# A change to a kernel

A Trainium2 kernel in Tile for eight cores. Each change is traced through the code before it is run; then its result is given, and at the end why.

## The inputs

From the reference program:

~~~python
D_MODEL = 1024
BATCH = 1
SEQ = 512
DEPTH = 2
CHUNK = 64
Q_BLOCK = 128
N_BUCKETS = 32
MAX_DISTANCE = 128
EPS = 1e-6
A_HEADS = D_MODEL // 256
A_QK_DIM = 64
A_V_DIM = 2 * A_QK_DIM
A_WIDTH = A_HEADS * A_V_DIM
CONV_CH = D_MODEL // 2
CONV_WIDTH = 31
EVEN_IN = 3 * A_WIDTH + 2 * CONV_CH
GLA_HEADS = 4
GLA_KEY = D_MODEL // 2
GLA_VAL = D_MODEL
GLA_DK = GLA_KEY // GLA_HEADS
GLA_DV = GLA_VAL // GLA_HEADS
GATE_RANK = 16
GATE_TAU = 16.0
ODD_IN = 2 * GLA_KEY + 2 * GLA_VAL + GATE_RANK
PEER_HEADS = 8
N_KEYS = 128
N_EXPERTS = N_KEYS * N_KEYS
PEER_TOPK = 16
PEER_KEY_DIM = 256
PEER_HALF = PEER_KEY_DIM // 2
TOKEN_BLOCK = 128
kernel_name = "hybrid_diffattn_conformer_gla_peer"
_drawn_inputs = setup_float32
def setup_float32(seed: int = 0) -> dict:
    key = jax.random.key(0)
    ks = iter(jax.random.split(key, 32))
    f32 = jnp.float32
    n_even = (DEPTH + 1) // 2
    n_odd = DEPTH // 2
    def nrm(shape, scale):
        return jax.random.normal(next(ks), shape, f32) * scale
    def gain(shape):
        return 1.0 + nrm(shape, 0.02)
    return {
        "x": nrm((BATCH, SEQ, D_MODEL), 1.0),
        "rel_bias": nrm((N_BUCKETS, A_HEADS), 0.1),
        "ln_mix": gain((DEPTH, D_MODEL)),
        "ln_ffn": gain((DEPTH, D_MODEL)),
        "even_w_in": nrm((n_even, D_MODEL, EVEN_IN), D_MODEL ** -0.5),
        "lam_q1": nrm((n_even, A_QK_DIM), 0.1),
        "lam_k1": nrm((n_even, A_QK_DIM), 0.1),
        "lam_q2": nrm((n_even, A_QK_DIM), 0.1),
        "lam_k2": nrm((n_even, A_QK_DIM), 0.1),
        "subln_g": gain((n_even, A_V_DIM)),
        "conv_w": nrm((n_even, CONV_WIDTH, CONV_CH), CONV_WIDTH ** -0.5),
        "conv_b": nrm((n_even, CONV_CH), 0.02),
        "conv_ln_g": gain((n_even, CONV_CH)),
        "conv_ln_b": nrm((n_even, CONV_CH), 0.02),
        "even_w_out": nrm((n_even, A_WIDTH + CONV_CH, D_MODEL), (A_WIDTH + CONV_CH) ** -0.5),
        "odd_w_in": nrm((n_odd, D_MODEL, ODD_IN), D_MODEL ** -0.5),
        "w_gate2": nrm((n_odd, GATE_RANK, GLA_KEY), GATE_RANK ** -0.5),
        "b_gate2": nrm((n_odd, GLA_KEY), 0.1),
        "gla_norm_g": gain((n_odd, GLA_DV)),
        "odd_w_out": nrm((n_odd, GLA_VAL, D_MODEL), GLA_VAL ** -0.5),
        "peer_w_query": nrm((DEPTH, D_MODEL, PEER_HEADS * PEER_KEY_DIM), D_MODEL ** -0.5),
        "peer_sub_keys": nrm((DEPTH, PEER_HEADS, 2, N_KEYS, PEER_HALF), PEER_HALF ** -0.5),
        "peer_u": nrm((DEPTH, N_EXPERTS, D_MODEL), D_MODEL ** -0.5),
        "peer_v": nrm((DEPTH, N_EXPERTS, D_MODEL), 0.25),
        "ln_final": gain((D_MODEL,)),
    }
def setup_float32(seed=0):
    import zlib
    import numpy as np
    out = dict(_drawn_inputs(seed))
    spreads = {}
    factors = {'lam_q1': 63.302,
     'conv_ln_g': 2.825,
     'conv_ln_b': 3.035,
     'gla_norm_g': 14.551,
     'ln_final': 8.117,
     'ln_ffn': 3.034,
     'subln_g': 2.951}
    for name, (base, spread) in spreads.items():
        noise = np.random.default_rng([zlib.crc32(name.encode()), seed]).standard_normal(out[name].shape)
        drawn = base * np.exp(spread * noise) if base else spread * noise
        out[name] = __import__('jax').numpy.asarray(drawn.astype(out[name].dtype))
    for name, factor in factors.items():
        out[name] = (out[name] * factor).astype(out[name].dtype)
    return out
def setup_inputs():
    return {k: jnp.asarray(v).astype(jnp.bfloat16) for k, v in setup_float32(0).items()}
~~~

## The kernel

This version passes the check below. Parts that the changes do not touch are left out, as marked.

~~~python
import math
import numpy as np
from concourse import bass, mybir
F32 = mybir.dt.float32
F16 = mybir.dt.float16
BF16 = mybir.dt.bfloat16
I32 = mybir.dt.int32
ACT = mybir.ActivationFunctionType
OP = mybir.AluOpType
AX = mybir.AxisListType
RG = [list(range(8))]
C8 = ("core_a", "core_b", "hbm")
C4 = ("core_a", "core_b")
NG = 2
T = 512
GT = T // NG
D = 1024
EPS = 1e-6
def input_shard_spec():
    return {
        "rel_bias": (None, C4),
        "conv_w": (None, None, C8),
        "conv_b": (None, C8),
        "w_gate2": (None, None, C4),
        "b_gate2": (None, C4),
        "peer_w_query": (None, None, C8),
        "peer_sub_keys": (None, C8, None, None, None),
        "peer_u": (None, C8, None),
        "peer_v": (None, C8, None),
    }
def _bucket(rel):
    nb, me = 16, 8
    ret = np.where(rel > 0, nb, 0)
    n = np.abs(rel)
    nf = np.maximum(n, 1).astype(np.float32)
    large = me + (np.log(nf / np.float32(me)) / np.float32(math.log(16.0)) * np.float32(nb - me)).astype(np.int32)
    large = np.minimum(large, nb - 1)
    return ret + np.where(n < me, n, large)
class _Step:
    __slots__ = ("pe", "dve", "act", "lat", "at", "acq", "rel", "alt")
    def __init__(self, pe=0.0, dve=0.0, act=0.0, lat=0.0, at=0.0, acq=(), rel=(), alt=False):
        self.alt = alt
        self.pe, self.dve, self.act, self.lat, self.at = pe, dve, act, lat, at
        self.acq, self.rel = acq, rel
class _Stream:
    def __init__(self, gen, after=(), t0=0.0, prio=0.0):
        self.gen, self.t0, self.prio = gen, t0, prio
        self.after = [a if isinstance(a, tuple) else (a, 0.0) for a in after]
        self.started = self.done = False
        self.ready = 0.0
        self.cost = None
class _Clock(dict):
    def dma(self, nbytes):
        self["dma"] = max(self["dma"], self["now"] + 1.0) + max(nbytes / 345e3, 0.36)
        return self["dma"] + 1.0
# ... lines 56 to 64 left out
                s.started = True
                s.ready = max([s.t0] + [a.ready + lag for a, lag in s.after])
                s.cost = next(s.gen)
            c = s.cost
            start = max(s.ready, c.at)
            if any(len(banks[t]) < c.acq.count(t) for t in c.acq):
                continue
            for t in c.acq:
                start = max(start, sorted(banks[t])[c.acq.count(t) - 1])
            if c.alt:
                start = max(start, min(clk["dve"], clk["act"]))
            else:
                for r in ("pe", "dve", "act"):
                    if getattr(c, r):
                        start = max(start, clk[r])
                        break
            best.append((start, s))
        if not best:
            assert all(s.done for s in streams)
            return
        lo = min(b[0] for b in best)
        start, s = next(b for b in best if b[0] <= lo + 0.25)
        c = s.cost
        if c.alt:
            if max(clk["dve"], start) + c.dve <= max(clk["act"], start) + c.act:
                c.act = 0.0
            else:
                c.dve = 0.0
        t = clk["now"] = start
        if c.pe:
            t = clk["pe"] = max(t, clk["pe"]) + c.pe
        e = t
        for r in ("dve", "act"):
            w = getattr(c, r)
            if w:
                clk[r] = max(t, clk[r]) + w
                e = max(e, clk[r])
        s.ready = e + c.lat
        for t in c.acq:
            banks[t].remove(min(banks[t]))
        for t in c.rel:
            banks[t].append(e + 0.1)
        try:
            s.cost = next(s.gen)
        except StopIteration:
            s.done = True
C = _Step
def kernel(tc, ins, outs):
    nc = tc.nc
    V, S, P, G, SY = nc.vector, nc.scalar, nc.tensor, nc.gpsimd, nc.sync
    ET = mybir.EngineType
    clk = _Clock(pe=0.0, dve=0.0, act=0.0, dma=0.0, now=0.0)
    AT = {}
    pid = SY.partition_id()
    p64 = SY.snap(pid * 64)
    p128 = SY.snap(pid * 128)
    hd = SY.snap((pid // 2) * 128)
    from contextlib import ExitStack
    with ExitStack() as es:
        cst = es.enter_context(tc.tile_pool(name="cst", bufs=1))
        one = es.enter_context(tc.tile_pool(name="one", bufs=1))
        two = es.enter_context(tc.tile_pool(name="two", bufs=2))
        pmm = es.enter_context(tc.tile_pool(name="pmm", bufs=2, space=bass.MemoryType.PSUM))
        ptp = es.enter_context(tc.tile_pool(name="ptp", bufs=2, space=bass.MemoryType.PSUM))
        psm = es.enter_context(tc.tile_pool(name="psm", bufs=2, space=bass.MemoryType.PSUM))
        es.enter_context(tc.manual_schedule(engines={ET.PE, ET.Activation, ET.DVE, ET.SP}))
        def coll(out_ap, in_ap, stream, us, **kw):
            with tc.collective(replica_groups=RG, shared_outs=[out_ap], sems=1, stream=stream) as cc:
                (recv,) = cc.sems
                n = cc.remote_dma_broadcast_einops(out_ap, in_ap, remote_sem=recv, **kw)
                cc.wait_inc(recv, n, acquire=[out_ap])
            w = min(max(clk["dma"] - clk["now"], 0.6), 3.0 if clk["now"] > 55 else 2.2)
            clk["dma"] = max(clk["dma"], clk["now"] + 0.6) + us
            return clk["now"] + w + us + 0.4
        def bmm(ps):
            return pmm.tile([128, 512], F32, name="mm" + ps, tag="mm")
        def bsm(g, n):
            return psm.tile([128, 512], F32, name=f"c{n}{g}", tag=f"c{g}")
        def const(arr, dt, name, pool=cst, tag=None):
            t = pool.tile(list(arr.shape), dt, name=name, **({"tag": tag} if tag else {}))
            d = nc.inline_tensor(np.ascontiguousarray(arr), name=name + "_c")
            SY.dma_start(t[:], d[:])
            return t
        eye = np.eye(128, dtype=np.float32)
        GELU = "gelu_apprx_tanh_and_others"
        LNEXP = "natural_log_exp_and_others"
        S.preload_act_table_set(LNEXP)
        gp = [one.tile([n, 128], F16, name=f"gp{i}", tag=f"sq{i}") for i, n in enumerate((33, 43))]
        gpb = [t[:].bitcast(BF16) for t in gp]
        V.memset(gp[0][:], 0.0)
        cvw = ins["conv_w"][0]
        G.dma_start(gpb[0][16:31, :], cvw[0:30, :].rearrange("(k o) c -> k (o c)", o=2))
        G.dma_start(gpb[0][31:32, 0:64], cvw[30:31, :])
        G.dma_start(gpb[0][32:33, :].rearrange("r (i c) -> r i c", i=2), ins["conv_b"][0:1, :].unsqueeze(1).broadcast_to([1, 2, 64]))
        G.dma_start(gpb[0][0:16, :], ins["ln_mix"].rearrange("l (k p) -> (l k) p", p=128))
        x_nat = one.tile([128, 4, D], BF16, name="x_nat", tag="t8")
        xv = ins["x"][0].rearrange("(t p) d -> p t d", p=128)
        SY.dma_start(x_nat[:, 0, :], xv[:, 0, :])
        SY.dma_start(x_nat[:, 1, :], xv[:, 1, :])
        w_in = ins["even_w_in"][0].rearrange("(k p) c -> p k c", p=128)
        wa = one.tile([128, 8, 384], BF16, name="wa", tag="wab")
        id16 = const(eye.astype(np.float16), F16, "id16")
        grow = one.tile([128, D], BF16, name="grow", tag="utq")
        SY.dma_start(grow[:], ins["ln_mix"][0:1, :].broadcast_to([128, D]))
        oh = np.zeros((32, 640), np.float32)
        oh[_bucket(np.arange(640) - 511), np.arange(640)] = 1.0
        rb = cst.tile([32, 1], BF16, name="rb")
        SY.dma_start(wa[:, :, 0:64], w_in[:, :, bass.ds(p64, 64)])
        SY.dma_start(wa[:, :, 64:128], w_in[:, :, bass.ds(512 + p64, 64)])
        SY.dma_start(rb[:], ins["rel_bias"][:, :])
        oh_t = const(oh.astype(np.float16), F16, "oh", two, "ohB2")
        SY.dma_start(wa[:, :, 128:192], w_in[:, :, bass.ds(1536 + p64, 64)])
        SY.dma_start(wa[:, :, 192:256], w_in[:, :, bass.ds(2048 + p64, 64)])
        i2 = cst.tile([128, 128], F16, name="i2")
        i2d = nc.inline_tensor(np.tile(np.concatenate([np.eye(64), np.eye(64)], 0), (1, 2)).astype(np.float16), name="i2_c")
        SY.dma_start(i2[:], i2d[:])
        SY.dma_start(wa[:, :, 256:384], w_in[:, :, bass.ds(1024 + hd, 128)])
        xo = one.tile([32, 2, D], BF16, name="xo", tag="gr0")
        lamt = one.tile([128, 4, 64], BF16, name="lamt", tag="cen1")
        G.dma_start(gpb[1][0:16, :], ins["ln_ffn"].rearrange("l (k p) -> (l k) p", p=128))
        for r0, src, n in ((16, ins["ln_final"][:], 8), (24, ins["subln_g"][0], 1), (25, ins["gla_norm_g"][0], 2)):
            G.dma_start(gpb[1][r0:r0 + n, :], src.rearrange("(k p) -> k p", p=128))
        for n in ("conv_ln_g", "conv_ln_b"):
            r0 = 27 if n == "conv_ln_g" else 35
            G.dma_start(gpb[1][r0:r0 + 8, :].rearrange("r (i c) -> r i c", i=2),
                         ins[n][0].rearrange("(r c) -> r c", c=64).unsqueeze(1).broadcast_to([8, 2, 64]))
        for i, k in enumerate(["lam_q1", "lam_k1", "lam_q2", "lam_k2"]):
            G.dma_start(lamt[:, i, :], ins[k][0:1, :].broadcast_to([128, 64]))
        def loads_late():
            for g in range(NG):
                SY.dma_start(xo[:, g, :], ins["x"][0, bass.ds(SY.snap(pid * 32 + g * GT), 32), :])
        AT.update(x0=3.0, x1=3.8, x2=12.8, x3=12.8, rb=5.6, gp=8.5, bt=12.1, gp1=14.0, xo=18.0, lam=17.0)
        clk["dma"] = 12.0
        gn = cst.tile([128, 76], F32, name="gn")
        g_mix = [gn[:, 0:8], gn[:, 8:16]]
        gcw, cbf = gn[:, 16:32], gn[:, 32:33]
        g_ffn = [gn[:, 33:41], gn[:, 41:49]]
        g_fin = gn[:, 49:57]
        g_sub = gn[:, 57:58]
        g_gla = gn[:, 58:60]
        lngh = gn[:, 60:68]
        lnbh = gn[:, 68:76]
        idb = cst.tile([128, 128], BF16, name="idb")
        epst = cst.tile([128, 1], F32, name="epst")
        V.memset(epst[:], EPS)
        ones16 = cst.tile([128, 128], BF16, name="ones16")
        V.memset(ones16[:], 1.0)
        warm = one.tile([128, 256], BF16, name="warm", tag="gt")
        V.memset(warm[:], 0.0)
        onesc = cst.tile([128, 128], F16, name="onesc")
        V.memset(onesc[:], 1.0 / 1024.0)
        onescb = cst.tile([128, 128], BF16, name="onescb")
        V.memset(onescb[:], 1.0 / 1024.0)
        qT = one.tile([128, T], F16, name="qT", tag="qT")
        kT = one.tile([128, T], F16, name="kT", tag="kT")
        V.memset(qT[:], 0.0)
        V.memset(kT[:], 0.0)
        vv = one.tile([128, 4, 128], F16, name="vv", tag="vv")
        ub = one.tile([128, 544], F16, name="ub", tag="gt2")
        V.memset(ub[:], 0.0)
        wg2 = cst.tile([32, 128], BF16, name="wg2")
        V.memset(wg2[:], 0.0)
        za = one.tile([32, GT], F16, name="za")
        V.memset(za[:], 1.0)
        V.tensor_copy(idb[:], id16[:])
        nlam = cst.tile([128, 1], F32, name="nlam")
        bt = one.tile([128, 512], F16, name="bt", tag="gsh")
        diag = one.tile([128, 16, 128], BF16, name="diag", tag="sxy")
        hT = [one.tile([128, 8, GT], F16, name=f"hT{g}", tag=f"ag{g}") for g in range(NG)]
        XT = [one.tile([128, 8, 32], F32, name=f"XT{g}") for g in range(NG)]
        ST0 = one.tile([128, 128], F32, name="state0")
        STATE = [None]
        iota4 = cst.tile([128, 128, 4], F16, name="iota4")
        iotn = cst.tile([128, 128], I32, name="iotn")
        tri_t = cst.tile([128, 128], F16, name="tri")
        cind_t = cst.tile([128, 2], F16, name="cind")
        spread = cst.tile([16, 240], F16, name="spread")
        skT = one.tile([128, 2, 128], BF16, name="skT")
        WQ, VT, UT, WB, WO1 = [None], [None, None], [None], [None], [None]
        RA, XN, AG, RQ, JF, GR, CO, RV, RR = ([None] * NG for _ in range(9))
        def rsqrt(x, y, a, b, pool=False):
            if pool:
                yield C(lat=9 * (0.26 + x.shape[-1] / 800.0) + 0.1)
                G.tensor_scalar(y.bitcast(I32), x.bitcast(I32), -0.5, float(0x5F3759DF), OP.mult, OP.add)
                for _ in range(2):
                    G.tensor_tensor(b, y, x, OP.mult)
                    G.tensor_tensor(b, b, y, OP.mult)
                    G.tensor_scalar(b, b, -0.5, 1.5, OP.mult, OP.add)
                    G.tensor_tensor(y, b, y, OP.mult)
                return
            w = x.shape[-1] / 960.0
            st = C(dve=0.07 + w, lat=0.1)
            yield st
            V.tensor_scalar(y.bitcast(I32), x.bitcast(I32), -0.5, float(0x5F3759DF), OP.mult, OP.add)
            for _ in range(2):
                yield st
                V.tensor_tensor(b, y, x, OP.mult)
                yield st
                V.scalar_tensor_tensor(b, b, -0.5, y, OP.mult, OP.mult)
                yield st
                V.scalar_tensor_tensor(y, b, 1.5, y, OP.add, OP.mult)
        def spin(ps, n):
            for _ in range(n):
                P.matmul(ps, ones16[:], ones16[:], start=True, stop=True)
        def st_warm():
            yield C(pe=6.0, acq=("mm",))
            ps = bmm("w")
            for _ in range(26):
                P.matmul(ps[:, 0:256], ones16[:], warm[:], start=True, stop=True)
            yield C(rel=("mm",))
        ss0 = cst.tile([128, 4], F32, name="ss0")
        r0t = [cst.tile([128, 3, 2], F32, name=f"r0t{g}") for g in range(NG)]
        TAB = [LNEXP]
        def table(name):
            if TAB[0] != name:
                S.preload_act_table_set(name)
                TAB[0] = name
        def rsq_act(y, ps, scale):
            table(LNEXP)
            S.activation(y, ps, ACT.Ln, scale=scale, bias=epst[0:ps.shape[0], :])
            S.activation(y, y, ACT.Exp, scale=-0.5)
        def rsq(y, ps, scale, tiles, w, lat, rel):
            if TAB[0] == LNEXP:
                yield C(act=w, lat=lat, rel=rel)
                rsq_act(y, ps, scale)
            else:
                m, _, a, b = tiles
                yield C(dve=0.1 + ps.shape[-1] / 960.0, lat=0.1, rel=rel)
                V.tensor_scalar(m, ps, scale, EPS, OP.mult, OP.add)
                yield from rsqrt(m, y, a, b, True)
        def sigm(y, x, w):
            yield C(act=3 * w + 0.3, lat=0.1)
            table(LNEXP)
            S.activation(y, x, ACT.Abs)
            S.activation(y, y, ACT.Exp, scale=-1.0)
            S.activation(y, y, ACT.Ln, bias=1.0)
            yield C(dve=w + 0.07, lat=0.1)
            V.scalar_tensor_tensor(y, x, 0.0, y, OP.min, OP.subtract)
            yield C(act=w, lat=0.1)
            table(LNEXP)
            S.activation(y, y, ACT.Exp)
        def st_vec():
            yield C(pe=0.1, lat=0.2, at=AT["gp"], acq=("tp",))
            tp = ptp.tile([128, 8, 128], BF16, name="tpg", tag="tp")
            P.transpose(tp[:, 0, 0:33], gpb[0][:, :], idb[0:33, 0:33])
            yield C(dve=0.15, rel=("tp",))
            V.tensor_copy(gn[:, 0:33], tp[:, 0, 0:33])
            yield C()
            G.tensor_tensor(diag[:], i2[:].unsqueeze(1).broadcast_to([128, 16, 128]),
                            gcw.unsqueeze(2).broadcast_to([128, 16, 128]), OP.mult)
        def st_late():
            yield C(pe=0.1, lat=0.2, at=AT["gp1"], acq=("tp",))
            tp = ptp.tile([128, 8, 128], BF16, name="tpg", tag="tp")
            P.transpose(tp[:, 0, 0:43], gpb[1][:, :], idb[0:43, 0:43])
            yield C(dve=0.4, rel=("tp",))
            V.tensor_copy(gn[:, 33:76], tp[:, 0, 0:43])
            V.tensor_scalar_mul(gn[:, 57:58], gn[:, 57:58], 1.0 - (0.8 - 0.6))
            yield C(dve=0.4, lat=0.1, at=AT["lam"])
            lamp = one.tile([128, 2, 64], F32, name="lamp", tag="bo0")
            V.tensor_tensor(lamp[:], lamt[:, 0:4:2, :], lamt[:, 1:4:2, :], OP.mult)
            lams = cst.tile([128, 2], F32, name="lams")
            V.tensor_reduce(lams[:], lamp[:], AX.X, OP.add)
            yield C(act=0.1, lat=0.1)
            lame = cst.tile([128, 2], F32, name="lame")
# ... lines 329 to 332 left out
        junks = one.tile([128, 4, D], BF16, name="junks", tag="co1")
        def st_m(g):
            for j in range(2):
                tt = 2 * g + j
                yield C(act=0.0 if j > g else 1.05, dve=1.15 if j > g else 0.0, lat=0.0 if j else -1.05, at=AT[f"x{tt}"])
                junk = junks[:, tt, :]
                if j > g:
# ... lines 340 to 347 left out
            xg = [two.tile([128, D], F16, name="xg0", tag="ohB2" if g else "ohA") for _ in range(2)]
# ... lines 349 to 355 left out
            for j in range(2):
                yield C(pe=0.47, lat=0.2, acq=("tp",))
                tp = ptp.tile([128, 8, 128], F16, name="tpx", tag="tp")
# ... lines 359 to 364 left out
        def st_bias():
            yield C(act=0.2, at=AT["rb"])
            rbb = cst.tile([32, 128], F16, name="rbb")
            S.copy(rbb[:], rb[:].broadcast_to([32, 128]))
            yield C(pe=0.6, lat=0.1, acq=("c0", "c1"))
            frow = one.tile([128, 640], F16, name="frow", tag="gr1")
# ... lines 371 to 378 left out
            skew = nc.dram_tensor("skew", [129 * 641], F16)
            SY.dma_start(skew[0:128 * 641].rearrange("(p n) -> p n", n=641)[:, 0:640], frow[:])
            SY.dma_start(x_nat[:, 2, :], xv[:, 2, :])
            SY.dma_start(x_nat[:, 3, :], xv[:, 3, :])
            SY.dma_start(bt[:], skew[0:128 * 640].rearrange("(p n) -> p n", n=640)[:, 127:639])
            clk["dma"] = 12.3
            for k in range(3):
# ... lines 386 to 389 left out
            clk["dma"] += 0.4
            yield C(dve=0.07, lat=0.1, at=AT['bt'])
            V.memset(bt[0:64, 448:512], -60000.0)
        def st_own():
            for g in range(NG):
                yield C(pe=0.2, lat=0.2, at=AT["xo"], acq=("tp",))
                tp = ptp.tile([128, 8, 128], BF16, name="tpo", tag="tp")
                for k in range(8):
                    P.transpose(tp[:, k, 0:32], xo[:, g, k * 128:(k + 1) * 128], idb[0:32, 0:32])
                yield C(act=0.3, rel=("tp",))
                S.copy(XT[g][:], tp[:, :, 0:32])
        def st_ap(g):
# ... lines 402 to 420 left out
            th = one.tile([64, GT], F32, name="th", tag="gt")
# ... lines 422 to 425 left out
            S.activation(th[:], th[:], ACT.Exp, scale=-1.0)
            S.activation(th[:], th[:], ACT.Ln, bias=1.0)
            yield C(act=0.26, lat=-0.26, rel=("mm",))
            S.copy(vv[:, 2 * g:2 * g + 2, :], pv[:, 0:256].rearrange("p (j c) -> p j c", j=2))
# ... lines 430 to 437 left out
        SA = [one.tile([128, 8, 64], F16, name=f"sndA{g}", tag=f"snd{g}") for g in range(NG)]
        def st_ac(g):
            c0 = g * GT
            for k0 in range(0, 16, 4):
                yield C(pe=0.6, lat=0.0 if k0 < 12 else 0.2, acq=() if k0 else ("mm",))
                if k0 == 0:
                    ps = bmm("a")
                    spin(ps[:, 256:384], 0 if g else 20)
                for kk in range(k0, k0 + 4):
                    P.matmul(ps[:, 0:256], diag[:, kk, :], ub[:, c0 + 2 * kk:c0 + 2 * kk + GT], start=kk == 0, stop=kk == 15)
            yield C(act=0.36, rel=("mm",))
            S.activation(SA[g][:, :, 32:64], ps[:, 0:256].rearrange("p (s t) -> p s t", t=32), ACT.Identity, bias=cbf)
        PP = [one.tile([128, 4, 512], F16, name="pp", tag="sndV")]
        def st_as(g, jl):
# ... lines 452 to 456 left out
            P.matmul(ps[:, 0:nk], qT[:, j * 128:(j + 1) * 128], kT[:, 0:nk], start=True, stop=False)
            P.matmul(ps[:, 0:nk], id16[:], bt[:, 512 - nk:512], start=False, stop=True)
            pp = PP[0][:, 2 * jl:2 * jl + 2, :]
            nm = two.tile([128, 1], F32, name="nm")
# ... lines 461 to 464 left out
            zz = two.tile([128, 1], F32, name="zz")
            S.activation(pe[:, 0:nk], ps[:, 0:nk], ACT.Exp, bias=nm[:], accum_out=zz[:])
            yield C(dve=0.35, lat=0.1)
            rz = two.tile([128, 1], F32, name="rz")
# ... lines 469 to 471 left out
            tp = ptp.tile([128, 4, 128], F16, name="tpp", tag="tp")
# ... lines 473 to 483 left out
        def st_ax(g):
            yield C()
            rcv = one.tile([128, 8, 64], F16, name=f"rcvA{g}", tag=f"rcvA{g}")
            RA[g] = rcv
            yield C(at=coll(rcv[:], SA[g][:], f"g{g}", 0.4, rearrange="R p S c -> S p R c"))
        def rs_tiles(g, n):
            t = [one.tile([128, n], F32, name=f"rs{k}{g}_{n}", tag=f"rs{k}{g}_{n}") for k in range(4)]
            return [u[:] for u in t]
        def norm(g, gn_, out_dt, act=True):
            x = XT[g]
            yield C(act=0.3)
            sq = one.tile([128, 8, 32], BF16, name=f"nsq{g}", tag=f"sq{g}")
            S.activation(sq[:], x[:], ACT.Square)
            yield C(dve=0.35, lat=-0.35)
            xg = one.tile([128, 8, 32], F32, name=f"nxg{g}", tag=f"xg{g}")
# ... lines 499 to 511 left out
            xn = one.tile([128, 8, 32], out_dt, name=f"xn{g}", tag=f"xn{g}")
            V.tensor_tensor(xn[:], xg[:], y.unsqueeze(1).broadcast_to([128, 8, 32]), OP.mult)
            XN[g] = xn
        def st_ga(g, kmajor=False):
            yield C()
            ag = one.tile([128, 8, 8, 32], F16, name=f"ag{g}", tag=f"ag{g}")
            AG[g] = ag
            xn = XN[g]
            if kmajor:
                a = coll(ag[:], xn[:], f"g{g}", 1.5, repeat="R p k t -> S p k R t")
            else:
                a = coll(ag[:].rearrange("p r k t -> p r (k t)"), xn[:].rearrange("p k t -> p (k t)"), f"g{g}", 1.5,
                         repeat="R p c -> S p R c")
            yield C(at=a)
        def w_out(g, w, cats):
            yield C(pe=1.75, lat=0.2, acq=(f"c{g}",))
            ps = bsm(g, "w")
            if WB[0] is not None and g:
                spin(ps[:, 256:384], 12)
            n = len(cats)
            for m in range(8):
                for i, c in enumerate(cats):
                    P.matmul(ps[:, m * 32:(m + 1) * 32], w[:, i, m * 128:(m + 1) * 128], c, start=i == 0, stop=i == n - 1)
            yield C(dve=0.34, lat=0.1, rel=(f"c{g}",))
            V.tensor_tensor(XT[g][:], ps[:, 0:256].rearrange("p (k t) -> p k t", t=32), XT[g][:], OP.add)
        def st_b1(g):
            rcv = RA[g]
            yield C(dve=0.3, lat=0.1)
            o = one.tile([128, 4, 32], F32, name=f"bo{g}", tag=f"bo{g}")
            V.scalar_tensor_tensor(o[:], rcv[:, 1:8:2, 0:32], nlam[:], rcv[:, 0:8:2, 0:32], OP.mult, OP.add)
            yield C(act=0.2, lat=0.1)
            sq = one.tile([128, 128], BF16, name=f"bsq{g}", tag=f"bsq{g}")
# ... lines 544 to 551 left out
            ca = one.tile([128, 4, 32], F16, name=f"bca{g}", tag=f"bca{g}")
            V.scalar_tensor_tensor(ca[:].rearrange("p h t -> p (h t)"), ov, g_sub, y, OP.mult, OP.mult)
            CA[g] = ca
        CA, CC = [None] * NG, [None] * NG
        def st_b2(g):
# ... lines 557 to 562 left out
            mu = one.tile([128, 32], F32, name=f"mu{g}")
# ... lines 564 to 566 left out
            cen = one.tile([128, 8, 32], F32, name=f"cen{g}", tag=f"cen{g}")
            V.tensor_tensor(cen[:], c, mu[:].unsqueeze(1).broadcast_to([128, 8, 32]), OP.subtract)
            yield C(act=0.3, lat=0.1)
            csq = one.tile([128, 8, 32], BF16, name=f"csq{g}", tag=f"sq{g}")
# ... lines 571 to 583 left out
            tn = one.tile([128, 8, 32], F32, name=f"ctn{g}", tag=f"xg{g}")
# ... lines 585 to 592 left out
            cc = one.tile([128, 4, 32], F16, name=f"bcc{g}", tag=f"bcc{g}")
# ... lines 594 to 597 left out
        def st_b3(g):
            yield from w_out(g, wo0[0], [CA[g][:, i, :] for i in range(4)] + [CC[g][:, i, :] for i in range(4)])
            yield from norm(g, g_ffn[0], F16, g == 0)
        SEG = ((0, 1, 16), (1, 1, 8), (2, 2, 5), (4, 4, 3), (8, 8, 1))
        NCAND = sum(n * b for _, n, b in SEG)
        SRC, SK, UTN = [None] * 16, [None], [0, 0]
        SYNC = mybir.DependencyInfo(mybir.DependencyClass.Sync, mybir.DependencyReason.DATA)
        LAST = []
        def paced(items, depth=2):
            for tile_of, src, nbytes, note, cond in items:
                while cond is not None and not cond():
                    yield C(at=clk["now"] + 0.3)
                yield C(at=max(clk["dma"] + (1.0 if depth == 1 else -1.6), 0.0))
                d = SY.dma_start(tile_of()[0], src)
                a = clk.dma(nbytes)
                if nbytes >= 2 ** 19:
                    clk["dma"] += 0.1
                    if len(LAST) > 1:
                        tc.add_manual_dep(d.ins, LAST[-depth].ins.name, SYNC, reason="short DMA queue")
                    LAST.append(d)
                if note:
                    note(a)
        def it_u(l, i0, n, tag):
            out, h = [], []
            for i in range(0, n, 2):
                def tile_of(i=i):
                    if i == 0:
                        h.append(one.tile([128, n, D], BF16, name="ust", tag=tag))
                    return h[0][:, i:i + 2, :], h[0][:, i, 0:1]
                def note(a, i=i):
                    for j in range(i, i + 2):
                        SRC[i0 + j] = (h[0][:, j, :], a)
                out.append((tile_of, ins["peer_u"][l, (i0 + i) * 128:(i0 + i + 2) * 128, :].rearrange("(i p) d -> p i d", p=128),
                            2 ** 19, note, None))
            return out
        def it_w(dst, src, n=2):
            out = []
            for k in range(0, 8, n):
                def tile_of(k=k):
                    if dst[0] is None:
                        dst[0] = one.tile([128, 8, D], BF16, name="wo", tag="wo")
                    return dst[0][:, k:k + n, :], dst[0][:, k, 0:1]
                out.append((tile_of, src.rearrange("(k p) c -> p k c", p=128)[:, k:k + n, :], n * 2 ** 18, None, None))
            return out
        def it_wq(l):
            def wq_of():
                WQ[0] = one.tile([128, 8, 256], BF16, name="wq")
                return WQ[0][:], WQ[0][:, 0, 0:1]
            def sk_of():
                SK[0] = one.tile([128, 2, 128], BF16, name="sk")
                return SK[0][:], SK[0][:, 0, 0:1]
            def note(a):
                AT["sk"] = a
            return [(wq_of, ins["peer_w_query"][l].rearrange("(k p) c -> p k c", p=128), 2 ** 19, None, None),
                    (sk_of, ins["peer_sub_keys"][l, 0].rearrange("s n d -> n s d"), 2 ** 17, note, None)]
        def it_c(t, arr, name):
            d = nc.inline_tensor(np.ascontiguousarray(arr), name=name + "_c")
            return [(lambda: (t[:], t[:].rearrange("p a b -> p (a b)")[:, 0:1] if len(t.shape) == 3 else t[:, 0:1]), d[:], 2 ** 17, None, None)]
        def st_load1(part):
            yield from paced(it_u(1, 4 * part, 4, ("us", "co0", "t8", "us")[part]), 1)
        def either(c, dst, src):
            if c.act:
                S.copy(dst, src)
            else:
                V.tensor_copy(dst, src)
        def transposes(dst, src, at):
            yield C(pe=0.6, lat=0.2, at=at + 0.8, acq=("tp",))
            tp = ptp.tile([128, 8, 128], BF16, name="tpu", tag="tp")
            for k in range(8):
                P.transpose(tp[:, k, :], src[:, k * 128:(k + 1) * 128], idb[:])
            c = C(act=0.9, dve=0.6, rel=("tp",), alt=True)
            yield c
            either(c, dst, tp[:])
        def st_ut(l, lo=0, hi=16):
            if lo == 0:
                UT[0] = one.tile([128, 8, 2048], BF16, name="ut", tag="utq")
            for i in range(lo, hi):
                while SRC[i] is None:
                    yield C(at=clk["now"] + 0.3)
                yield from transposes(UT[0][:, :, i * 128:(i + 1) * 128], *SRC[i])
                SRC[i] = None
                UTN[l] = i + 1
        def st_sk():
            yield C(pe=0.2, lat=0.2, at=AT["sk"] + 2.0, acq=("tp",))
            tp = ptp.tile([128, 8, 128], BF16, name="tps", tag="tp")
            for p in range(2):
                P.transpose(tp[:, p, :], SK[0][:, p, :], idb[:])
            yield C(act=0.26, rel=("tp",))
            S.copy(skT[:], tp[:, 0:2, :])
        PEND = []
        def st_lv(l):
# ... lines 689 to 691 left out
            for k in range(8):
                def tile_of(k=k):
                    v = one.tile([128, 8, 256], BF16, name="vt", tag=f"wv{k}")
                    VT[l].append([v, 0.0])
                    return v[:], v[:, 0, 0:1]
                def note(a, k=k):
                    VT[l][k][1] = a
                def cond(k=k):
                    return k // 2 * 2 in PEND if l else UTN[0] >= 2 * k + 2
# ... lines 701 to 703 left out
        def st_rq(g):
            wq, ag = WQ[0], AG[g]
            q = one.tile([128, 2, GT], F16, name=f"rq{g}", tag="kT" if g else "qT")
# ... lines 707 to 717 left out
        def st_rs(g):
# ... lines 719 to 726 left out
            sxy = one.tile([128, 2, 4, 128], F32, name="sxy", tag="sxy")
# ... lines 728 to 730 left out
            v16 = one.tile([128, 2, 2, 16], F32, name="v16")
            sy = sxy[:, 1]
            def top16(outs_, srcs, tmps, n):
                w = 0.07 + n / 960.0
                for o, s in zip(outs_, srcs):
                    yield C(dve=w)
                    V.max(o[:, 0:8], s)
                for o, s, t in zip(outs_, srcs, tmps):
                    yield C(dve=w)
                    V.match_replace(t, o[:, 0:8], s, -3.0e38)
                for o, t in zip(outs_, tmps):
                    yield C(dve=w)
                    V.max(o[:, 8:16], t)
# ... lines 744 to 746 left out
            ix = one.tile([128, 2, 2, 16], I32, name="ix")
            V.tensor_scalar(ix[:], v16[:].bitcast(I32), 127, None, OP.bitwise_and)
            cand = one.tile([128, 2, NCAND], F32, name="cand")
            code = one.tile([128, 2, NCAND], F32, name="code")
            def grid(src, dst):
                o = 0
                for a, n, b in SEG:
                    V.tensor_tensor(dst[:, :, o:o + n * b].rearrange("p h (a b) -> p h a b", b=b),
                                    src[:, :, 0, a:a + n].unsqueeze(3).broadcast_to([128, 2, n, b]),
                                    src[:, :, 1, 0:b].unsqueeze(2).broadcast_to([128, 2, n, b]), OP.add)
                    o += n * b
            grid(v16, cand)
            cx = one.tile([128, 2, 2, 16], F32, name="cx")
            V.tensor_scalar(cx[:, :, 0, :], ix[:, :, 0, :], float(128 * 1024), None, OP.mult)
            V.tensor_scalar(cx[:, :, 1, :], ix[:, :, 1, :], 1024.0, None, OP.mult)
            c16 = one.tile([128, 2, 16], F32, name="c16")
            ctmp = one.tile([128, 2, NCAND], F32, name="ctmp")
# ... lines 764 to 766 left out
            e = one.tile([128, 2, NCAND], F32, name="e")
# ... lines 768 to 784 left out
            z = one.tile([128, 2], F32, name="z")
# ... lines 786 to 788 left out
            m16 = one.tile([128, 32], F32, name="m16")
# ... lines 790 to 792 left out
            rz = one.tile([128, 2], F32, name="rzr")
            V.reciprocal(rz[:], z[:])
            V.tensor_scalar(rz[:], rz[:], 1e-6, None, OP.mult)
            mi = one.tile([128, 32], I32, name="mi")
            V.tensor_copy(mi[:], m16[:])
            dec = one.tile([128, 3, 32], I32, name="dec")
# ... lines 799 to 801 left out
            gu = one.tile([128, 32], F32, name="gu")
            V.tensor_copy(gu[:], dec[:, 2, :])
            jd = one.tile([128, 3, 2, 16], F16, name=f"jd{g}")
# ... lines 805 to 808 left out
        def st_rt(g):
            jd = JD[g]
            yield C(pe=0.5, lat=0.2, acq=("tp",))
            tp = ptp.tile([128, 8, 128], F16, name="tpr", tag="tp")
# ... lines 813 to 816 left out
            sr = one.tile([16, 8, 3, 32], F16, name="sr", tag=f"snd{g}")
            S.copy(sr[:].rearrange("p s l t -> p l s t"), tp[0:16, 0:6, :].rearrange("p (l j) (q t) -> p l (j q) t", l=3, t=32))
            yield C()
            rr = one.tile([16, 8, 96], F16, name=f"rr{g}", tag=f"rcvA{g}")
            RR[g] = rr
            yield C(at=coll(rr[:], sr[:].rearrange("p s l t -> p s (l t)"), f"g{g}", 0.4, rearrange="R p S c -> S p R c"))
        JD = [None] * NG
        def st_rj(g):
            rr = RR[g]
            yield C(pe=0.3, lat=0.2, acq=(f"c{g}",))
            pj = bsm(g, "j")
            for h in range(8):
                P.matmul(pj[:, 0:96], spread[:, 112 - 16 * h:240 - 16 * h], rr[:, h, :], start=h == 0, stop=h == 7)
            yield C(act=0.2, rel=(f"c{g}",))
            jf = one.tile([128, 3, 32], F16, name=f"jf{g}")
            JF[g] = jf
            S.copy(jf[:], pj[:, 0:96].rearrange("p (l t) -> p l t", t=32))
        def st_rg(g):
            jf = JF[g]
            def tb(i, lo, n):
                return jf[:, i, lo * 4:(lo + n) * 4].rearrange("p (b t) -> p b t", t=4).unsqueeze(2).broadcast_to([128, n, 128, 4])
            gs = one.tile([128, 8, 16, 32], F16, name="gs", tag="t8")
            for b0 in range(0, 8, 2):
                yield C(dve=1.8, lat=0.2)
                A = two.tile([128, 2, 128, 4], F16, name="ohA", tag="ohA")
                B = two.tile([128, 2, 128, 4], F16, name="ohB", tag="ohB2")
# ... lines 843 to 855 left out
            gr = one.tile([128, 8, 16, 32], F16, name=f"gr{g}", tag=f"gr{g}")
# ... lines 857 to 859 left out
        def st_u(g, l):
# ... lines 861 to 863 left out
            co = one.tile([128, 16, GT], F16, name=f"co{g}", tag=f"co{g}")
            CO[g] = co
            for i0 in range(0, 16, 2):
                while UTN[l] < i0 + 2:
                    yield C(at=clk["now"] + 0.3)
                ut = UT[0]
                for i in range(2):
                    yield C(pe=1.05, acq=() if i else ("mm",))
                    if i == 0:
                        ps = bmm("u")
                    for k in range(8):
                        P.matmul(ps[:, i * 256:(i + 1) * 256], ut[:, k, (i0 + i) * 128:(i0 + i + 1) * 128], ag[:, :, k, :],
                                 start=k == 0, stop=k == 7)
                while CC[1] is None:
# ... lines 878 to 881 left out
        def st_gate(g):
            co, gr = CO[g], GR[g]
            for i in range(0, 16, 2):
                yield C(dve=0.6)
                cv = co[:, i:i + 2, :].rearrange("p i (r t) -> p i r t", t=32)
                V.tensor_tensor(cv, cv, gr[:, :, i:i + 2, :].rearrange("p r i t -> p i r t"), OP.mult)
        def st_v(g, l):
            co, vt = CO[g], VT[l]
            snd = one.tile([128, 8, 8, 32], F16, name="sndV", tag="sndV")
            rcv = one.tile([128, 8, 8, 32], F16, name=f"rcvV{g}", tag=f"gr{g}")
            RV[g] = rcv
            for k0 in range(0, 8, 2):
# ... lines 894 to 908 left out
                if k0 >= 4:
                    lo, hi = (0, 6) if k0 == 4 else (6, 8)
                    AT[f"v{g}{lo}"] = coll(rcv[:, :, lo:hi, :].rearrange("p r k t -> p r (k t)"), snd[:, :, lo:hi, :].rearrange("p r k t -> p r (k t)"),
                             f"g{g}", 1.1 if lo == 0 else 0.4, rearrange="R p S c -> S p R c") + (1.4 if lo else 0.0)
        def reduce(g):
            rcv = RV[g]
            for lo, hi in ((0, 6), (6, 8)):
                yield C(pe=0.13 * (hi - lo), lat=0.2 if lo else 0.0, at=AT[f"v{g}{lo}"], acq=() if lo else (f"c{g}",))
                if lo == 0:
                    ps = bsm(g, "r")
                for r in range(8):
                    P.matmul(ps[:, lo * 32:hi * 32], id16[:], rcv[:, r, lo:hi, :].rearrange("p k t -> p (k t)"), start=r == 0, stop=r == 7)
            yield C(dve=0.34, lat=0.1, rel=(f"c{g}",))
            V.tensor_tensor(XT[g][:], ps[:, 0:256].rearrange("p (k t) -> p k t", t=32), XT[g][:], OP.add)
        def st_lg():
            w2 = ins["odd_w_in"][0].rearrange("(k p) c -> p k c", p=128)
            wb = one.tile([128, 8, 528], BF16, name="wb", tag="wab")
# ... lines 926 to 939 left out
        def st_lw():
            yield from paced(it_w(WO1, ins["odd_w_out"][0]), 1)
        def st_c1(g):
            if g == 0:
                table(LNEXP)
            yield from reduce(g)
            yield from norm(g, g_mix[1], F16)
            yield from st_ga(g, kmajor=True)
        RG_, FLAG = [None] * NG, []
        def st_g(g):
            wb, ag = WB[0], AG[g]
            def av(k):
                return ag[:, k, :, :].rearrange("p r t -> p (r t)")
# ... lines 953 to 967 left out
            ab = one.tile([128, 256], F32, name="gab", tag="gt")
            table(LNEXP)
            S.activation(ab[:], pz2[:, 0:256], ACT.Abs)
            S.activation(ab[:], ab[:], ACT.Exp, scale=-1.0)
            S.activation(ab[:], ab[:], ACT.Ln, bias=1.0)
            for j in range(2):
                yield C(pe=1.05, lat=0.1 if j else 0.0, acq=() if j else ("mm",))
# ... lines 975 to 979 left out
                if j == 0:
                    yield C(dve=0.33, lat=-0.33, rel=(f"c{g}",))
                    la = one.tile([128, 256], F16, name="gla")
# ... lines 983 to 990 left out
            er = one.tile([128, 256], F32, name="ger", tag="gt2")
            table(LNEXP)
            S.activation(er[:], pr[:, 0:256], ACT.Exp)
            dc = one.tile([128, 4], F32, name="gdc")
            S.activation(dc[:], pr[:, 256:260], ACT.Exp)
            p2v = ps2[:].rearrange("p (j c) -> p j c", j=2)
            gv = one.tile([128, 2, 128], F16, name="ggv")
            kd = one.tile([128, 2, 128], F16, name="gkd")
# ... lines 999 to 1017 left out
            st = one.tile([128, 4, 128], F32, name="state", tag="gt2")
            sh = one.tile([128, 4, 128], F16, name="gsh")
# ... lines 1020 to 1034 left out
            gq = one.tile([128, GT], F16, name="gq")
            S.mul(gq[:], ps[:, 0:256], 128 ** -0.5)
            gt = one.tile([128, GT], F32, name="gt", tag="gt")
            gg = one.tile([128, GT], F32, name="gg", tag="vv")
            yield C(pe=0.2, lat=0.2, acq=(f"c{g}",))
            po = bsm(g, "go")
            for c in range(4):
                P.matmul(po[:, c * 64:c * 64 + 64], sh[:, c, :], gq[:, c * 64:c * 64 + 64], start=True, stop=True)
            yield C(act=0.26, lat=-0.2)
            osq = one.tile([128, GT], BF16, name="osq")
            S.activation(osq[:], po[:, 0:256], ACT.Square)
            if g:
                yield C(act=0.26, lat=0.1)
                table(GELU)
                S.activation(gt[:], ps[:, 256:512], ACT.Tanh, scale=0.5)
            else:
                yield from sigm(gt[:], ps[:, 256:512], 0.26)
            yield C(dve=0.33, lat=-0.3, rel=("mm",))
            if g:
                V.scalar_tensor_tensor(gg[:], gt[:], 1.0, ps[:, 256:512], OP.add, OP.mult)
            else:
                V.tensor_tensor(gg[:], gt[:], ps[:, 256:512], OP.mult)
            yield C(dve=0.4, lat=-0.1, rel=(f"c{g}",))
            snd = one.tile([128, 8, 48], F32, name=f"sndG{g}", tag=f"snd{g}")
            V.scalar_tensor_tensor(snd[:, :, 0:16].bitcast(F16), po[:, 0:256].rearrange("p (s t) -> p s t", t=32), 0.5 if g else 1.0,
                                   gg[:].rearrange("p (s t) -> p s t", t=32), OP.mult, OP.mult)
            yield C(pe=0.13, lat=0.2, acq=(f"c{g}",))
            pss = bsm(g, "ss")
            P.matmul(pss[:, 0:256], ones16[:], osq[:], start=True, stop=True)
            yield C(dve=0.33, rel=(f"c{g}",))
            V.tensor_copy(snd[:, :, 16:48], pss[:, 0:256].rearrange("p (s t) -> p s t", t=32))
            rcv = one.tile([128, 8, 48], F32, name=f"rcvG{g}", tag=f"rcvA{g}")
            RG_[g] = rcv
            yield C()
            yield C(at=coll(rcv[:], snd[:], f"g{g}", 1.1, rearrange="R p S c -> S p R c"))
        def st_h(g):
            rcv = RG_[g]
            ssv = rcv[:, :, 16:48]
            og = rcv[:, :, 0:16].bitcast(F16)
            m, y, a, b = rs_tiles(g, 128)
            yield C(dve=0.2, lat=0.1)
            V.tensor_tensor(m.rearrange("p (h t) -> p h t", t=32), ssv[:, 0:8:2, :], ssv[:, 1:8:2, :], OP.add)
            if g:
                yield C(dve=0.2, lat=0.1)
                V.tensor_scalar(m, m, 1.0 / 256, EPS, OP.mult, OP.add)
                yield from rsqrt(m, y, a, b, True)
            else:
                yield C(act=0.45, lat=0.1)
                rsq_act(y, m, 1.0 / 256)
            yield C(dve=0.5, lat=0.1)
            cat = one.tile([128, 8, 32], F16, name=f"hcat{g}", tag=f"sq{g}")
            for i in range(2):
                V.scalar_tensor_tensor(cat[:, i:8:2, :], og[:, i:8:2, :], g_gla[:, i:i + 1],
                                       y.rearrange("p (h t) -> p h t", t=32), OP.mult, OP.mult)
            yield from w_out(g, WO1[0], [cat[:, i, :] for i in range(8)])
            yield from norm(g, g_ffn[1], F16, g == 0)
        def st_f(g):
            x = XT[g]
            rcv = RV[g]
            xg = one.tile([128, 8, 32], BF16, name=f"fxg{g}", tag=f"xn{g}")
            sq = one.tile([128, 8, 32], BF16, name=f"nsq{g}", tag=f"sq{g}")
            if g:
                table(LNEXP)
            for lo, hi in ((0, 6), (6, 8)):
                w = (hi - lo) / 8.0
                yield C(pe=0.13 * (hi - lo), lat=0.2, at=AT[f"v{g}{lo}"] + (0.0 if g else 0.8), acq=() if lo else (f"c{g}",))
                if lo == 0:
                    ps = bsm(g, "r")
                for r in range(8):
                    P.matmul(ps[:, lo * 32:hi * 32], id16[:], rcv[:, r, lo:hi, :].rearrange("p k t -> p (k t)"), start=r == 0, stop=r == 7)
                yield C(dve=0.07 + 0.27 * w, lat=0.1, rel=(f"c{g}",) if lo else ())
                V.tensor_tensor(x[:, lo:hi, :], ps[:, lo * 32:hi * 32].rearrange("p (k t) -> p k t", t=32), x[:, lo:hi, :], OP.add)
                yield C(dve=0.07 + 0.27 * w, lat=0.1)
                V.tensor_tensor(xg[:, lo:hi, :], x[:, lo:hi, :], g_fin[:, lo:hi].unsqueeze(2).broadcast_to([128, hi - lo, 32]), OP.mult)
                yield C(act=0.05 + 0.25 * w, lat=-0.05 - 0.25 * w)
                S.activation(sq[:, lo:hi, :], x[:, lo:hi, :], ACT.Square)
                yield C(pe=0.7 * w, lat=0.1 if lo else 0.0, acq=(f"c{g}",) if lo else ("tp",))
                if lo == 0:
                    tp = ptp.tile([128, 8, 128], BF16, name="tpy", tag="tp")
                for k in range(lo, hi):
                    P.transpose(tp[0:32, k, :], xg[:, k, :], idb[:])
            ps = bsm(g, "n")
            for k in range(8):
                P.matmul(ps[0:32, 0:1], sq[:, k, :], ones16[:, 0:1], start=k == 0, stop=k == 7)
            m, y, a, b = [t[0:32, :] for t in rs_tiles(g, 1)]
            if g:
                yield C(act=0.35, lat=0.1, rel=(f"c{g}",))
                rsq_act(y, ps[0:32, 0:1], 1.0 / D)
            else:
                yield C(dve=0.1, lat=0.1, rel=(f"c{g}",))
                V.tensor_scalar(m, ps[0:32, 0:1], 1.0 / D, EPS, OP.mult, OP.add)
                yield from rsqrt(m, y, a, b, True)
                yield C(lat=5.0)
            yield C(act=0.5, dve=0.5, rel=("tp",))
            yo = [two.tile([32, 512], BF16, name="yo", tag="ohA") for _ in range(2)]
            tv = tp[0:32, :, :].rearrange("p k d -> p (k d)")
            S.activation(yo[0][:], tv[:, 0:512], ACT.Copy, scale=y)
            V.tensor_scalar(yo[1][:], tv[:, 512:1024], y, None, OP.mult)
            for h in range(2):
                ya = one.tile([32, 8, 512], BF16, name=f"ya{g}{h}", tag=("wo", "utq", "co0", "t8")[2 * g + h])
                coll(ya[:], yo[h][:], f"g{g}", 0.75, repeat="R t d -> S t R d")
                SY.dma_start(outs[0][0, g * GT:(g + 1) * GT, h * 512:(h + 1) * 512].rearrange("(r t) d -> t r d", t=32), ya[:])
        def K(gen, *after, t0=0.0, prio=0.0):
            s = _Stream(gen, after, t0, prio)
            streams.append(s)
            return s
        streams = []
        wo0 = [None]
        m = [K(st_m(0), prio=0.1), K(st_m(1), prio=0.7)]
        bias = K(st_bias(), prio=0.05)
        vec = K(st_vec(), prio=0.45)
        K(st_warm(), prio=0.0)
        ap = [K(st_ap(g), (m[g], 1.5 * g), prio=0.4 + g) for g in range(2)]
        hold = []
        as_, ac, ax, b1, b2 = [], [], [], [], []
        own = K(st_own(), bias, prio=0.85)
        late = K(st_late(), bias, prio=0.85)
        for g in range(2):
            as_.append([K(st_as(g, jl), *ap[:g + 1], bias, *hold, prio=0.5 + g) for jl in range(2)])
            ac.append(K(st_ac(g), *ap[:g + 1], vec, *hold, t0=14, prio=0.6 + g))
            ax.append(K(st_ax(g), *as_[g], ac[g]))
            b1.append(K(st_b1(g), ax[g], late, own, prio=0.9 + 1.6 * g))
            b2.append(K(st_b2(g), ax[g], late, own, prio=0.9 + 1.6 * g))
            hold = [(b2[0], 0.6)]
        ia = np.broadcast_to(np.arange(128, dtype=np.float16)[None, :, None], (128, 128, 4))
        ib = np.broadcast_to(np.arange(128, dtype=np.int32)[None, :], (128, 128))
        ic = (np.arange(240)[None, :] == 112 + np.arange(16)[:, None]).astype(np.float16)
        ld0 = K(paced([i for k in range(3, 6) for i in it_u(0, 2 * k, 2, f"wv{k}")] + it_w(wo0, ins["even_w_out"][0])
                       + [i for k in range(6, 8) for i in it_u(0, 2 * k, 2, f"wv{k}")] + it_wq(0)), bias, prio=0.01)
        lq = K(paced(it_c(iotn, ib, "ib") + it_c(iota4, ia, "ia") + it_c(spread, ic, "ic")), ld0, prio=0.01)
        b3 = [K(st_b3(g), b1[g], b2[g], ld0, prio=0.9 + 1.6 * g) for g in range(2)]
        ut = K(st_ut(0), bias, prio=3.5)
        uts = []
        for l in range(2):
            ga = [K(st_ga(g), b3[g], prio=0) for g in range(2)]
            sk = K(st_sk(), lq, prio=4)
            rq = [K(st_rq(g), ga[g], lq, prio=4) for g in range(2)]
            rs = [K(st_rs(0), rq[0], sk, prio=5)]
            rt = [K(st_rt(0), rs[0], prio=3.2)]
            rg = [K(st_rg(0), K(st_rj(0), rt[0], prio=3.3), *uts, prio=5)]
            rs.append(K(st_rs(1), rq[1], rs[0], prio=6))
            rt.append(K(st_rt(1), rs[1], prio=3.2))
            rg.append(K(st_rg(1), K(st_rj(1), rt[1], prio=3.3), rg[0], prio=6))
            if l == 0:
                lv = K(st_lv(0), lq, prio=0.02)
            u = [K(st_u(g, l), ga[g], ax[1], prio=(6.8 if l == 0 else 8) + 0.1 * g) for g in range(2)]
            if l == 0:
                lg = K(st_lg(), ap[0], ap[1], lv, rg[0], prio=0.02)
                lw = K(st_lw(), b3[0], b3[1], lg, rt[1], prio=0.02)
            gate = [K(st_gate(g), u[g], rg[g], prio=5.5 + g) for g in range(2)]
            v = [K(st_v(0, l), gate[0], lv, prio=7)]
            v.append(K(st_v(1, l), gate[1], v[0], prio=7.5))
            if l == 0:
                lq = K(paced(it_wq(1), 1), lw, rq[0], rq[1], prio=0.03)
                c1 = [K(st_c1(g), v[g], prio=2 + g) for g in range(2)]
                ld = [K(st_load1(0), lq, prio=0.04)]
                ld.append(K(st_load1(1), c1[0], ld[0], prio=0.04))
                ld.append(K(st_load1(2), rg[1], ld[1], prio=0.04))
                for i in range(4):
                    if i == 3:
                        ld.append(K(st_load1(3), uts[0], ld[2], prio=0.04))
                    uts.append(K(st_ut(1, 4 * i, 4 * i + 4), u[0], u[1], ld[i], *uts[-1:], prio=7.9))
                ut = uts[3]
                gg0 = K(st_g(0), c1[0], lg, prio=2)
                gg = [gg0, K(st_g(1), c1[1], gg0, prio=3)]
                lv = K(st_lv(1), gg[1], prio=0.05)
                b3 = [K(st_h(g), gg[g], lw, prio=2 + g) for g in range(2)]
            else:
                for g in range(2):
                    K(st_f(g), v[g], prio=2 + g)
        _weave(streams, clk)
~~~

## The check

Each version is built for the chip and then run in the instruction-level simulator with its race detector on. The run must end, and the outputs must be finite and agree with the reference within bounds. A version can fail by a data race, a semaphore race, a deadlock, NaN or inf, wrong values, a read of memory that it has not written, or a refusal by the build. The simulator fills memory that was never written with NaN and refuses most reads of bytes that still belong to an earlier tile. Tile gives a tile its slot at its first write; tiles of one tag take their slots in the order in which the code first writes them, while other ready work may be reordered; a deadlock over slots is found when the kernel is built.

## Change 1, to the kernel above

~~~diff
--- before.py
+++ after.py
@@ -193,7 +193,7 @@
         def loads_late():
             for g in range(NG):
                 SY.dma_start(xo[:, g, :], ins["x"][0, bass.ds(SY.snap(pid * 32 + g * GT), 32), :])
-        AT.update(x0=3.0, x1=3.8, x2=12.8, x3=12.8, rb=5.6, gp=8.5, bt=12.1, gp1=14.0, xo=18.0, lam=17.0)
+        AT.update(x0=3.0, x1=3.8, x2=14.6, x3=14.6, rb=5.6, gp=8.5, bt=12.1, gp1=14.0, xo=18.0, lam=17.0)
         clk["dma"] = 12.0
         gn = cst.tile([128, 76], F32, name="gn")
         g_mix = [gn[:, 0:8], gn[:, 8:16]]
@@ -1163,7 +1163,7 @@
                        + [i for k in range(6, 8) for i in it_u(0, 2 * k, 2, f"wv{k}")] + it_wq(0)), bias, prio=0.01)
         lq = K(paced(it_c(iotn, ib, "ib") + it_c(iota4, ia, "ia") + it_c(spread, ic, "ic")), ld0, prio=0.01)
         b3 = [K(st_b3(g), b1[g], b2[g], ld0, prio=0.9 + 1.6 * g) for g in range(2)]
-        ut = K(st_ut(0), bias, prio=3.5)
+        ut = K(st_ut(0), bias, m[1], prio=3.5)
         uts = []
         for l in range(2):
             ga = [K(st_ga(g), b3[g], prio=0) for g in range(2)]
~~~

### Trace

1. Hunk by hunk.
 - Hunk 1: `AT.update(... x2=14.6, x3=14.6 ...)` in place of 12.8. `AT` feeds `_Step.at`, a modelled start time. It can alter issue order and, for `alt` steps, the engine of a copy; no DMA, tile, shape or semaphore call changes.
 - Hunk 2: `ut = K(st_ut(0), bias, m[1], prio=3.5)`. Stream `st_ut(0)` gains `m[1]` as predecessor. It touches when tile `ut` (tag `utq`, 8*2048*2 = 32768 bytes per partition) is first written, and `tp` banks.

2. Hunk 1, readers of the entries. `st_m(g)` yields `at=AT[f"x{tt}"]` with `tt = 2 * g + j`: g=0 takes x0, x1 (3.0, 3.8, unchanged); g=1 takes x2, x3 (14.6). Could the real data be read too early or too late? The loads `SY.dma_start(x_nat[:, 2, :], xv[:, 2, :])` and tile 3 sit in `st_bias` and are traced there; the read's semaphore is made from the access history. A read traced at a later modelled time still follows those writes in trace order: the loads belong to a stream at prio 0.05 whose start is about 5.6. If that held at 12.8, it holds at 14.6.

3. Tag `utq`, one buffer. `grow` is written at the start by `SY.dma_start(grow[:], ...)`; `ut` has the same tag. Does moving `m[1]` 1.8 later let `ut`'s first write precede `m[1]`'s instructions? The body of `st_m` is partly left out, but `grow` has no printed reader elsewhere, so `st_m` is its likely reader. `st_ut(0)` needs `SRC[0]`, whose time is about 14.8, with `at + 0.8`. Under hunk 1 alone that could come before `st_m(1)` reads `grow`; the copy into `ut` would then wait for a release of `grow` that a later instruction on the same queue must give: a cycle. Hunk 2 answers this: a stream takes its first `next(s.gen)` after its predecessors, whose `ready` values enter `max([s.t0] + [a.ready + lag ...])`. So every `st_m(1)` instruction is traced before `UT[0] = one.tile(...)` is written.

4. Is the new edge circular? `m[1]` is `K(st_m(1), prio=0.7)` with no predecessors, takes `tp` and gives it back per pass. `m` is bound before the line and is not rebound in the outer scope. No cycle.

5. Does delaying `ut` starve a load? `ld0` puts `it_u(0, 2*k, 2, f"wv{k}")` for k=3..7 into separate tags, with `wo` between wv5 and wv6, and `wq` and `sk` at the end; each condition is `None`. First trip wv3, middle wv5, last wv7: none wants a slot that `ut` must free. `st_lv(0)` reuses `wv{k}` under `UTN[0] >= 2 * k + 2`: k=0 waits for two transposed blocks, k=3 for eight, k=7 for sixteen. It polls with `at=clk["now"] + 0.3`, so it merely slides. `st_u` polls `UTN[l] < i0 + 2` alike.

6. Some other one-slot tags whose old tenant is used by `m[1]` or by group 1.
 - `t8`: `x_nat`, then `gs` in `st_rg(0)`; `co1`: `junks`, then `co1` in `st_u(1)`, which follows `ga[1]` and so group 1's chain.
 - `gs` follows `rt[0]`, `rq[0]` and `lq`. `ld0` carries at least 10 MB or so at 345e3 bytes per unit, so `lq` ends past 35, against roughly 18 for `m[1]`.
 - `qT`/`kT`: `st_rq` rewrites these tags, and `st_as(1)` reads the old tiles. `rq` is behind `lq` too; `st_as(1)` is behind `ap[1]` and `b2[0]`, in the twenties. A shift of 1.8 does not invert that.
 - `wab`: `lg` names `ap[0], ap[1]`.
 - `gt2`: `ub` is read by `st_ac(1)`; `st_g` comes far later.

7. Tag `ohB2`, two buffers: `oh_t`, then `st_m(1)`'s two `xg0` tiles, the second needing `oh_t` released. `oh_t` belongs to the bias work; a later `st_m(1)` stays behind it. `ohA` serves `st_m(0)`, unmoved. The `gt` tag: `th` of `st_ap(1)` now comes later still after `st_ap(0)`.

8. PSUM: `tp` holders acquire one bank and release it, and `_weave` refuses a start when `len(banks[t])` is short. Collectives: `st_ax(1)` stays behind `b2[0]` through `hold`, on its own stream `g1`. Table state is LNEXP throughout this phase, and `table` follows issue order.

9. Weighing: no operand or byte changes; order moves, and with it perhaps the engine of an `alt` copy. The riskiest access is `ut`'s first write into `grow`'s slot, closed by the added `m[1]`. What is left is an unprinted order dependence in `_weave`, `st_m` or `st_bias`; none appears in printed lines. Forecast: it passes.

Verdict before the run: it passes the check (chance of passing: 90 in 100).

### Result

The version passed the check.

## Why change 1 passed

A near version deadlocked:

~~~text
concourse.bass_interp.DeadlockException: Deadlock detected!
Tile ut_326 (needed by I-442, InstTensorCopy from kernel.py::662) is waiting for a slot of tag 'utq' of pool 'one' (bufs=1); all of that tag's slots are held by grow_130.
Tile tpo_461 (needed by I-462, InstMatmult from kernel.py::398) is waiting for a slot of tag 'tp' of pool 'ptp' (bufs=2); all of that tag's slots are held by tpu_412, tpu_450.
Tile vt_851 (needed by I-852, InstDMACopy from kernel.py::611) is waiting for a slot of tag 'wv1' of pool 'one' (bufs=1); all of that tag's slots are held by ust_251.
If the tiles on a line above must be live at the same time, raise bufs= for their tag or give some of them another tag.
[cut]
~~~

From that version to this one:

~~~diff
--- before.py
+++ after.py
@@ -1164,5 +1164,5 @@
         lq = K(paced(it_c(iotn, ib, "ib") + it_c(iota4, ia, "ia") + it_c(spread, ic, "ic")), ld0, prio=0.01)
         b3 = [K(st_b3(g), b1[g], b2[g], ld0, prio=0.9 + 1.6 * g) for g in range(2)]
-        ut = K(st_ut(0), bias, prio=3.5)
+        ut = K(st_ut(0), bias, m[1], prio=3.5)
         uts = []
         for l in range(2):
~~~

The fragile place is tag `utq` of pool `one`, with one slot. `grow` takes it at the start through `SY.dma_start(grow[:], ...)`, and `ut`, with the same tag, is first written by the copy out of `tp` in `transposes`. That copy can only get the slot once every reader of `grow` has run.

With x2 and x3 moved to 14.6, `st_m(1)` starts later in the model. With only `bias` as predecessor, `st_ut(0)` could be woven in ahead of it. The near version shows this: `ut_326`, needed by I-442, an InstTensorCopy, waits for 'utq', held by `grow_130`. The blocked copy is ahead, in a hand-scheduled engine order, of what would release `grow`. That this is `st_m(1)` work follows from the repair, which adds only `m[1]` as a predecessor; the lines that read `grow` are left out. The `tpo_461` line (both 'tp' slots held by `tpu_412` and `tpu_450`) and the `vt_851` line (waiting on `ust_251`) are likely consequences: transposed blocks that cannot be copied out keep 'tp', and blocks not yet transposed keep their sources.

`K(st_ut(0), bias, m[1], prio=3.5)` prevents it: `st_ut(0)` is first advanced only after `m[1]`, so `ut`'s first write follows `grow`'s readers. The deciding rule, one slot passed on only after the old tile's last access, comes from the message and Tile's release rule.

On a chip. No chip run of this version is shown, and a pass in the simulator leaves that open.

The trace in hindsight. The forecast was right, for the real cause. Step 3 decided it: it named `grow` and `ut` on 'utq', predicted the cycle under hunk 1 alone, and closed it with the added `m[1]`. The near version's deadlock confirms that prediction.

Step 3 took `st_m` as `grow`'s reader although its body is left out, and the predecessor test in `_weave` is left out too; the result supports both. Step 6 is false at "at least 10 MB or so": `ld0` prints five `it_u` items of 2^19, four `wo` items of 2^19, and `wq` and `sk` at 2^19 and 2^17, 5,373,952 bytes, about 15.6 units at 345e3 each. With 0.1 more for each of the ten large items, and from a DMA clock of at least 12.7, `ld0` ends near 29 or later and the three items of `lq` near 30 or later. The step's "past 35" is therefore not supported by the printed lines either, but 30 is still well after its estimate of 18 for `m[1]`, so its conclusion stands.

To carry over. When a modelled start time in a hand-woven schedule is moved later, check each one-slot tag whose old tile that stream still reads, and confirm that the stream first writing the next tile of the tag names it as a predecessor, directly or through a chain, or comes well after it in the model.
